# A change to a kernel

A Trainium2 kernel in Tile for eight cores. Each change is traced through the code before it is run; then its result is given, and at the end why.

## The inputs

From the reference program:

~~~python
D_MODEL = 1024
BATCH = 1
SEQ = 256
DEPTH = 2
HEAD_DIM = 64
ROPE_THETA = 10000.0
Q_BLOCK = 128
NORM_EPS = 1e-6
NEG_INF = -1e30
NSA_HEADS = 8
NSA_GROUPS = 2
NSA_HPG = NSA_HEADS // NSA_GROUPS
CMP_LEN = 32
CMP_STRIDE = 16
CMP_HIDDEN = 256
SEL_LEN = 64
SEL_TOPN = 16
WINDOW = 512
FORCE_SCORE = 1e4
RET_HEADS = 4
RET_QK_DIM = 64
RET_V_DIM = 128
RET_CHUNK = 128
FOX_HEADS = 8
D_FF = 2816
N_EXPERTS = 8
TOP_K = 2
D_FF_EXPERT = 3584
N_DENSE = (DEPTH + 1) // 2
N_MOE = DEPTH // 2
NSA_Q = NSA_HEADS * HEAD_DIM
NSA_KV = NSA_GROUPS * HEAD_DIM
RET_QK = RET_HEADS * RET_QK_DIM
RET_V = RET_HEADS * RET_V_DIM
FOX_W = FOX_HEADS * HEAD_DIM
IN_SPLITS = (NSA_Q, NSA_KV, NSA_KV, NSA_KV, NSA_KV, NSA_KV, NSA_KV, 3 * NSA_HEADS,
             RET_QK, RET_QK, RET_V, RET_V,
             FOX_W, FOX_W, FOX_W, FOX_HEADS,
             3 * D_MODEL)
D_IN = sum(IN_SPLITS)
kernel_name = 'hybrid_nsa_retention_fox_moe_block'
_drawn_inputs = setup_float32
def setup_float32(seed: int = 0) -> dict:
    key = jax.random.key(0)
    keys = iter(jax.random.split(key, 32))
    def nrm(shape, scale):
        return jax.random.normal(next(keys), shape, jnp.float32) * scale
    D = D_MODEL
    L_dh = CMP_LEN * HEAD_DIM
    return {
        'x': nrm((BATCH, SEQ, D), 1.0),
        'c': nrm((BATCH, D), 1.0),
        'ada_w': nrm((DEPTH, D, 6 * D), 0.5 * D ** -0.5),
        'ada_b': nrm((DEPTH, 6 * D), 0.02),
        'norm_mix': 1.0 + nrm((DEPTH, D), 0.02),
        'norm_ffn': 1.0 + nrm((DEPTH, D), 0.02),
        'w_in': nrm((DEPTH, D, D_IN), D ** -0.5),
        'cmp_k_pe': nrm((DEPTH, CMP_LEN, HEAD_DIM), 0.1),
        'cmp_k_w1': nrm((DEPTH, L_dh, CMP_HIDDEN), L_dh ** -0.5),
        'cmp_k_w2': nrm((DEPTH, CMP_HIDDEN, HEAD_DIM), CMP_HIDDEN ** -0.5),
        'cmp_v_pe': nrm((DEPTH, CMP_LEN, HEAD_DIM), 0.1),
        'cmp_v_w1': nrm((DEPTH, L_dh, CMP_HIDDEN), L_dh ** -0.5),
        'cmp_v_w2': nrm((DEPTH, CMP_HIDDEN, HEAD_DIM), CMP_HIDDEN ** -0.5),
        'fox_f_bias': 3.0 + nrm((DEPTH, FOX_HEADS), 0.5),
        'w_read_nsa': nrm((DEPTH, NSA_Q, D), NSA_Q ** -0.5),
        'w_read_ret': nrm((DEPTH, RET_V, D), RET_V ** -0.5),
        'w_read_fox': nrm((DEPTH, FOX_W, D), FOX_W ** -0.5),
        'w_out': nrm((DEPTH, D, D), D ** -0.5),
        'ffn_w1': nrm((N_DENSE, D, D_FF), D ** -0.5),
        'ffn_w3': nrm((N_DENSE, D, D_FF), D ** -0.5),
        'ffn_w2': nrm((N_DENSE, D_FF, D), D_FF ** -0.5),
        'router_w': nrm((N_MOE, D, N_EXPERTS), D ** -0.5),
        'moe_w1': nrm((N_MOE, N_EXPERTS, D, D_FF_EXPERT), D ** -0.5),
        'moe_w3': nrm((N_MOE, N_EXPERTS, D, D_FF_EXPERT), D ** -0.5),
        'moe_w2': nrm((N_MOE, N_EXPERTS, D_FF_EXPERT, D), D_FF_EXPERT ** -0.5),
        'final_norm': 1.0 + nrm((D,), 0.02),
    }
def setup_float32(seed=0):
    import zlib
    import numpy as np
    out = dict(_drawn_inputs(seed))
    spreads = {}
    factors = {'norm_mix': 4.91,
     'norm_ffn': 3.58,
     'cmp_k_pe': 8.0,
     'cmp_k_w2': 2.843,
     'cmp_v_pe': 6.912,
     'final_norm': 2.804}
    for name, (base, spread) in spreads.items():
        noise = np.random.default_rng([zlib.crc32(name.encode()), seed]).standard_normal(out[name].shape)
        drawn = base * np.exp(spread * noise) if base else spread * noise
        out[name] = __import__('jax').numpy.asarray(drawn.astype(out[name].dtype))
    for name, factor in factors.items():
        out[name] = (out[name] * factor).astype(out[name].dtype)
    return out
def setup_inputs():
    return {k: jnp.asarray(v).astype(jnp.bfloat16) for k, v in setup_float32(0).items()}
~~~

## The kernel

This version passes the check below. Parts that the changes do not touch are left out, as marked.

~~~python
import math
import numpy as np
import ml_dtypes
import concourse.bass as bass
from concourse import mybir
BF = mybir.dt.bfloat16
F32 = mybir.dt.float32
H = mybir.dt.float16
U16 = mybir.dt.uint16
ALU = mybir.AluOpType
ACTF = mybir.ActivationFunctionType
AX = mybir.AxisListType
AXES = ("core_a", "core_b", "hbm")
GROUPS = [list(range(8))]
EPS = 1e-6
NEG = -1e30
TMW = 352
CAP = 96
NX = 2
NCH = 14
PW = 262
def input_shard_spec():
# ... lines 23 to 44 left out
def _tables():
# ... lines 46 to 66 left out
    ang = np.arange(256, dtype=np.float64)[None, :] * np.tile(inv, 4)[:, None]
# ... lines 68 to 86 left out
def kernel(tc, ins, outs):
    nc = tc.nc
    pe, dve, act, pool, sp = nc.tensor, nc.vector, nc.scalar, nc.gpsimd, nc.sync
    T = {k: nc.inline_tensor(v, name="tab_" + k) for k, v in _tables().items()}
    pid = nc.partition_id()
    SYNC = mybir.DependencyInfo(mybir.DependencyClass.Sync, mybir.DependencyReason.DATA)
    ORDERED = {pe.engine, dve.engine, act.engine}
# ... lines 94 to 99 left out
    ):
# ... lines 101 to 103 left out
        def load(out, in_, k=None):
# ... lines 105 to 113 left out
            for a in range(k1):
                y = slice(a * sh[1] // k1, (a + 1) * sh[1] // k1)
                for b in range(k2):
# ... lines 117 to 125 left out
                    for j, tj in reversed(_chain):
                        if acc >= pace[0]:
                            tc.add_manual_dep(i.ins, j.ins.name, SYNC, reason="pace")
# ... lines 129 to 131 left out
        CB = 12288
        OFF = {"ada": 0, "f13": CB, "f2": 23552}
# ... lines 134 to 138 left out
        RING = (o_ + 31) // 32 * 32
        assert RING >= 5 * CB
        def wt(nm, shape, l):
            return rp.tile(shape, BF, name=f"{nm}_{l}", offset=OFF[nm])
        def PS(dt=F32):
            _cnt[0] += 1
            w = 512 if dt == F32 else 1024
            return pp.tile([128, w], dt, name=f"ps{_cnt[0]}", tag="ps")
        def mm(out, lhsT, rhs, start, stop):
            return pe.matmul(out, lhsT=lhsT, rhs=rhs, start=start, stop=stop)
        def warm(n, after=None):
            p = PS()
            for _ in range(n):
                if after is None:
                    mm(p[:, 0:256], identb, identb_t[:, 2:4, :], True, True)
                else:
                    mm(p[:, 0:256], identb, after, True, True)
        def tt_(name="t"):
            return tp.tile([128, 257], F32, name=name, tag="t", bufs=4)
        def rab(name="rab"):
            return tp.tile([128, 256], F32, name=name, tag="rab", bufs=4)
        rows = cp.tile([32, 128], BF, name="rows")
        rowp = cp.tile([64, 128], BF, name="rowp")
        ada = [None, None]
        def load_ada(l):
            w = wt("ada", [128, 8, 768], l)
            for h in range(2):
                load(
                    w[:, :, h * 384 : (h + 1) * 384],
                    ins["ada_w"][l, :, h * 384 : (h + 1) * 384].rearrange("(k p) f -> p k f", p=128),
                    None if l else 1,
                )
            ada[l] = w
        load_ada(0)
        act.dma_start(out=rows[0:8, :], in_=ins["c"][0, :].rearrange("(k p) -> k p", p=128))
        identb_t = cp.tile([128, 4, 128], BF, name="cbt")
# ... lines 175 to 180 left out
        xs = cp.tile([128, 2, 128], BF, name="xs")
        act.dma_start(out=xs[:], in_=ins["x"][0].rearrange("(j p) d -> p j d", p=128))
        colsb = cp.tile([128, 64], BF, name="colsb")
        nhalf = cp.tile([128, 2], F32, name="nhalf")
        pool.memset(nhalf[:], -0.5)
        tanh0 = cp.tile([128, 2], F32, name="tanh0")
        act.activation(tanh0[:], nhalf[:], ACTF.Tanh)
        identf = cp.tile([128, 128], F32, name="identf")
        identh_t = cp.tile([128, 128], H, name="identh")
        identh = identh_t[:]
        Rmf = cp.tile([128, 128], F32, name="Rmf")
        cs = cp.tile([128, 4, 256], F32, name="cs")
        U = cp.tile([128, 256], H, name="U")
        iota1 = cp.tile([128, 256], H, name="iota1")
        cmt = cp.tile([128, 2, 16], F32, name="cm")
        dec = cp.tile([128, 256], F32, name="dec")
        fb = cp.tile([128, 2], BF, name="fb")
        rw = cp.tile([128, 8], BF, name="rw")
        def load_tables():
            load(cs[:, 0:2], T["cs"][:, :, :])
            pool.tensor_copy(cs[0:64, 2:4], cs[0:64, 0:2])
            pool.memset(cs[64:128, 2], 1.0)
            pool.memset(cs[64:128, 3], 0.0)
            load(Rmf[:], T["Rm"][:, :])
        def load_tables2():
            load(cmt[:], T["cm"][:, :, :])
            load(identh_t[:], T["ch"][:, :])
            load(U[:], T["U"][:, :])
            for l in range(2):
                for q, nm in enumerate(("cmp_k_pe", "cmp_v_pe")):
                    b = l * 32 + q * 16
                    load(rowp[b : b + 16, :], ins[nm][l].rearrange("(j h) d -> j (h d)", h=2))
            load(fb[:], ins["fox_f_bias"][:, :].rearrange("l o -> o l").to_broadcast([128, 2]))
            load(dec[:], T["dec"][bass.ds(pid * 128, 128), :])
        zero = cp.tile([1, 128], BF, name="zero")
        pool.memset(zero[:], 0.0)
        rt = PS(BF)
        pe.transpose(rt[:, 0:25], rows[0:25, :], identb[0:25, 0:25])
        cols = cp.tile([128, 25], F32, name="cols")
# ... lines 220 to 223 left out
        xT = ap.tile([128, 256], F32, name="xT", tag="xT", bufs=2)
        dve.tensor_copy(xT[:], xp[:, 0:256])
        th = tp.tile([128, 8], F32, name="thc")
        act.activation(th[:], cols[:, 0:8], ACTF.Tanh, scale=0.5)
        sc2 = tp.tile([128, 8], F32, name="sc2")
        dve.scalar_tensor_tensor(sc2[:], in0=th[:], scalar=1.0, in1=cols[:, 0:8], op0=ALU.add, op1=ALU.mult)
        scb = cp.tile([128, 8], H, name="scb")
        dve.tensor_scalar(scb[:], in0=sc2[:], scalar1=0.5, scalar2=None, op0=ALU.mult)
        _ag = [0]
        def allgather(mine, w, pool_=None, tag=None, bufs=1):
            _ag[0] += 1
            ev = (pool_ or ap).tile([128, 8, w], H, name=f"ev{_ag[0]}", tag=tag or f"ev{_ag[0]}", bufs=bufs)
            with tc.collective(replica_groups=GROUPS, shared_outs=[ev[:]], sems=1) as cc:
                (recv,) = cc.sems
                inc = cc.remote_dma_broadcast_einops(
                    ev[:].bitcast(U16), mine.bitcast(U16), remote_sem=recv, repeat="R p f -> S p R f"
                )
                cc.wait_inc(recv, inc, acquire=[ev[:]])
            return ev
        mods, shs = [None, None], [None, None]
        def mod_mm(l, mine):
            w = ada[l]
            p = PS()
            for j in range(6):
                for k in range(8):
                    mm(p[:, j : j + 1], w[:, k, j * 128 : (j + 1) * 128], scb[:, k : k + 1], k == 0, k == 7)
            dve.tensor_tensor(mine.bitcast(F32), in0=p[:, 0:6], in1=cols[:, 8 + 6 * l : 14 + 6 * l], op=ALU.add)
        def mod_fin(l, ev):
            g = cp.tile([128, 48], F32, name="modg")
            dve.tensor_copy(g[:].rearrange("p (r c) -> p r c", c=6), ev.bitcast(F32))
            m = cp.tile([128, 8], F32, name=f"mod{l}")
# ... lines 255 to 259 left out
            sh = cp.tile([128, 2, 8], H, name=f"sh{l}")
            dve.tensor_copy(sh[:, 0, :], g[:, 0:8])
            dve.tensor_tensor(sh[:, 1, :], in0=g[:, 0:8], in1=sh[:, 0, :], op=ALU.subtract)
            sh2 = cp.tile([128, 8], F32, name=f"shf{l}")
            dve.tensor_copy(sh2[:], g[:, 24:32])
            mods[l], shs[l] = m, (sh, sh2)
        modp = cp.tile([128, 12], H, name="modp")
# ... lines 267 to 269 left out
        def send_x(x, gsc, sh, low=False, route=False):
            w = PW + 48 if route else PW + 258 if low else PW
            pay = ap.tile([128, w], H, name=f"pay{_ag[0]}", tag="pay")
            sq = tp.tile([128, 256], BF, name="sq")
            act.activation(sq[:], x[:], ACTF.Square, scale=1.0 / 32)
            dve.tensor_scalar(pay[:, 0:256], in0=x[:], scalar1=gsc, scalar2=None, op0=ALU.mult)
            if route:
                yl = tp.tile([128, 258], H, name="yl")
                dve.scalar_tensor_tensor(yl[:, 0:256], in0=x[:], scalar=gsc, in1=pay[:, 0:256], op0=ALU.mult, op1=ALU.subtract)
            elif low:
                dve.scalar_tensor_tensor(pay[:, PW : PW + 256], in0=x[:], scalar=gsc, in1=pay[:, 0:256], op0=ALU.mult, op1=ALU.subtract)
            if sh is not None:
                pool.tensor_copy(pay[:, 256:257], sh)
                if route:
                    pool.tensor_tensor(yl[:, 256:257], in0=sh, in1=pay[:, 256:257], op=ALU.subtract)
                elif low:
                    pool.tensor_tensor(pay[:, PW + 256 : PW + 257], in0=sh, in1=pay[:, 256:257], op=ALU.subtract)
                    pool.memset(pay[:, PW + 257 : PW + 258], 0.0)
            else:
                pool.memset(pay[:, 256:257], 0.0)
            pool.memset(pay[:, 257:258], 0.0)
            p = PS()
            for j in range(2):
                mm(p[:, j : j + 1], sq[:, j * 128 : (j + 1) * 128], onesb[:, 0:1], True, True)
            dve.tensor_scalar(pay[:, 258:262].bitcast(F32), in0=p[:, 0:2], scalar1=EPS / 8, scalar2=None, op0=ALU.add)
            if route:
                p = PS()
                for j in range(3):
                    for q, y in enumerate((pay, yl)):
                        c = slice(j * 128, (j + 1) * 128)
                        mm(p[:, j * 8 : j * 8 + 8], y[:, c] if j < 2 else y[:, 256:257].to_broadcast([128, 128]), rw[:], q == 0, q == 1)
                act.copy(pay[:, PW : PW + 48].bitcast(F32), p[:, 0:24])
            last[0] = pay
            return allgather(pay[:], w, tag="evx" if low and not route else "evo")
        def get_rstd(ev):
            ss = tp.tile([128, 2], F32, name="ss")
            dve.tensor_reduce(
                ss[:], in_=ev[:, :, 258:262].bitcast(F32).rearrange("p r j -> p j r"), axis=AX.X, op=ALU.add
            )
            r = tp.tile([128, 2], F32, name="rstd", bufs=2)
            pool.tensor_tensor(r[:], in0=ss[:], in1=nhalf[:], op=ALU.pow)
            return r
        def rstd_row(r):
            p = PS()
            for j in range(2):
                mm(p[:, j * 128 : (j + 1) * 128], r[:, j : j + 1].to_broadcast([128, 128]), identf[:], True, True)
            rx = tp.tile([128, 257], F32, name="rx")
            pool.memset(rx[:, 256:257], 1.0)
            act.copy(rx[:, 0:256], p[:, 0:256])
            return rx
        W = {}
# ... lines 321 to 324 left out
            def new(nm, n):
                W[nm] = wt(nm, [128, 8, n], l)
                return W[nm]
            def ld(w, c, s, n):
                load(w[:, :, c : c + n], src[l, :, s].rearrange("(k p) f -> p k f", p=128))
# ... lines 330 to 382 left out
        def mixing(l, ev, x, m):
            w = dict(W)
            sh = shs[l][0]
            TM = w["TM"]
            def wcol(nm, c=0):
                return lambda k: w[nm][:, k, c : c + 128]
            def proj(lhs, low=False, lo=0):
                p = PS()
                for k in range(8):
                    mm(p[lo:128, 0:257], lhs(k), ev[:, k, 0:257], k == 0, k == 7 and not low)
                if low:
                    for k in range(8):
                        mm(p[lo:128, 0:257], lhs(k), ev[:, k, PW : PW + 257], False, k == 7)
                return p
            def evac(p, rx, lo=0):
                t = tt_()
                dve.tensor_tensor(t[lo:128], in0=p[lo:128, 0:257], in1=rx[lo:128], op=ALU.mult)
                return t
            half = bass.ds((pid % 2) * 128, 128)
            def tmbias():
                bp = PS()
                for k in range(8):
                    mm(bp[:, 0:TMW], sh[:, 0, k : k + 1].to_broadcast([128, 128]), TM[:, k, :], k == 0, False)
                    mm(bp[:, 320:TMW], sh[:, 1, k : k + 1].to_broadcast([128, 128]), TM[:, k, 320:TMW], False, k == 7)
                b = tp.tile([128, TMW], F32, name="btm")
                act.copy(b[:], bp[:, 0:TMW])
                return b
            r = get_rstd(ev)
            vt = ap.tile([128, 2, 320], H, name=f"vt{l}", tag="vt")
            zg = tp.tile([128, 2, 32], F32, name="zg")
            def tmproj(j):
                p = PS()
                for k in range(8):
                    mm(p[:, 0:TMW], ev[:, k, j * 128 : (j + 1) * 128], TM[:, k, :], k == 0, False)
                    mm(p[:, 320:TMW], ev[:, k, PW + j * 128 : PW + (j + 1) * 128], TM[:, k, 320:TMW], False, k == 7)
                return p
            def zgate(j, p):
                dve.scalar_tensor_tensor(
                    zg[:, j, :], in0=p[:, 320:352], scalar=r[:, j : j + 1], in1=bias_tm[:, 320:352], op0=ALU.mult, op1=ALU.add
                )
            def vtok(j, p):
                dve.scalar_tensor_tensor(
                    vt[:, j, :], in0=p[:, 0:320], scalar=r[:, j : j + 1], in1=bias_tm[:, 0:320], op0=ALU.mult, op1=ALU.add
                )
            def rot(t, z):
                p = PS()
                mm(p[z, 0:257], Rmf[z, z], t[z, :], True, True)
                return p
            def rope_a(t, c, z):
                a = rab("ra")
                act.activation(a[z], t[z, 0:256], ACTF.Identity, bias=t[z, 256:257])
                pool.tensor_tensor(a[z], in0=a[z], in1=cs[z, c, :], op=ALU.mult)
                return a
            def rope_s(p, z):
                rbs = tp.tile([128, 1], F32, name="rbs", bufs=2)
                act.copy(rbs[z], p[z, 256:257])
                return rbs
            def rope_b(p, rbs, c, z):
                b = rab("rb")
                dve.scalar_tensor_tensor(b[z], in0=p[z, 0:256], scalar=rbs[z], in1=cs[z, c + 1, :], op0=ALU.add, op1=ALU.mult)
                return b
            def rope_o(a, b, nm, eng, z):
                o = tp.tile([128, 256], F32, name="q" + nm)
                eng.tensor_tensor(o[z], in0=a[z], in1=b[z], op=ALU.add)
                return o
            al, hi_ = slice(0, 128), slice(64, 128)
            def split(dst, src, n):
                dve.tensor_copy(dst[:, :, 0:n], src)
                dve.tensor_tensor(dst[:, :, n : 2 * n], in0=src, in1=dst[:, :, 0:n], op=ALU.subtract)
            def pairs(src, h0, nm, eng):
                x2 = tp.tile([128, 2, 256], H, name="x2" + nm)
# ... lines 454 to 462 left out
                else:
                    eng.tensor_tensor(x2[oth, 1, 1:256], in0=src[z, 1:256], in1=x2[own, 0, 0:255], op=ALU.subtract)
                    first = tp.tile([128, 1], H, name="first")
# ... lines 466 to 468 left out
            def hid_bias():
                p = PS()
                for q in range(2):
                    o_ = l * 32 + q * 16
                    for j in range(16):
                        mm(p[q * 64 : q * 64 + 64, 0:1], w["kv1"][:, q, j, :], colsb[:, o_ + j : o_ + j + 1], j == 0, j == 15)
                b = tp.tile([128, 1], F32, name="hbias")
                act.copy(b[:], p[:, 0:1])
                return b
            def hid_mm(h, x2, q):
                for j in range(16):
                    mm(h[q * 64 : q * 64 + 64, 0:30], w["kv1"][:, q, j, :], x2[:, :, 2 * j : 2 * j + 225 : 16], j == 0, j == 15)
            def hid_a(h, hb_):
                lo = tp.tile([128, 15], F32, name="cl")
                act.copy(lo[:], h[:, 15:30])
                hv = tp.tile([128, 15], F32, name="ch")
                dve.scalar_tensor_tensor(hv[:], in0=h[:, 0:15], scalar=hb_[:], in1=lo[:], op0=ALU.add, op1=ALU.add)
                t = tp.tile([128, 15], F32, name="ct")
                act.activation(t[:], hv[:], ACTF.Tanh, scale=0.5)
                return hv, t
            def hid_b(hv, t):
                u = tp.tile([128, 15], F32, name="cu")
                dve.scalar_tensor_tensor(u[:], in0=t[:], scalar=1.0, in1=hv[:], op0=ALU.add, op1=ALU.mult)
                s = tp.tile([128, 30], H, name="cs")
                dve.tensor_scalar(s[:, 0:15], in0=u[:], scalar1=0.5, scalar2=None, op0=ALU.mult)
                dve.scalar_tensor_tensor(s[:, 15:30], in0=u[:], scalar=0.5, in1=s[:, 0:15], op0=ALU.mult, op1=ALU.subtract)
                return allgather(s[:], 30, tp, "evc")
            def scores(q, k, fox=False):
                S = PS()
                mm(S[:, 0:128], q[:, 0:128], k[:, 0:128], True, False)
                mm(S[:, 128:384], q[:, 128:256], k[:, 0:256], False, False)
                if fox:
                    for h in range(2):
                        mm(S[:, 0:128], lneg[:, h, 0:1].to_broadcast([128, 128]), U[:, 0:128], False, False)
                        mm(S[:, 128:384], lneg[:, h, 0:1].to_broadcast([128, 128]), U[:, 0:256], False, False)
                        mm(S[:, 256:384], lneg[:, h, 1:2].to_broadcast([128, 128]), U[:, 0:128], False, False)
                mm(S[:, 0:128], identb, cmask, False, False)
                mm(S[:, 256:384], identb, cmask, False, True)
                return S
            def smax(S):
                mx = tp.tile([128, 2], F32, name="mx", bufs=2)
                dve.reduce_max(mx[:, 0:1], in_=S[:, 0:128], axis=AX.X)
                dve.reduce_max(mx[:, 1:2], in_=S[:, 128:384], axis=AX.X)
                nm = tp.tile([128, 2], F32, name="nm", bufs=2)
                dve.tensor_scalar(nm[:], in0=mx[:], scalar1=-0.125, scalar2=None, op0=ALU.mult)
                return nm
            def sexp(S, nm):
                P = tp.tile([128, 384], H, name="P", bufs=3)
                sm = tp.tile([128, 2], F32, name="sm", bufs=3)
                act.activation(P[:, 0:128], S[:, 0:128], ACTF.Exp, bias=nm[:, 0:1], scale=0.125, accum_out=sm[:, 0:1])
                act.activation(P[:, 128:384], S[:, 128:384], ACTF.Exp, bias=nm[:, 1:2], scale=0.125, accum_out=sm[:, 1:2])
                return P, sm
            def diag(sm, g, eng=dve):
                rc = tp.tile([128, 2], F32, name="rc", bufs=2)
                dve.reciprocal(rc[:], sm[:])
                if g is not None:
                    rg_ = tp.tile([128, 2], F32, name="rgt", bufs=2)
                    eng.tensor_tensor(rg_[:], in0=rc[:], in1=gate[:, :, g], op=ALU.mult)
                    rc = rg_
                D = tp.tile([128, 2, 128], H, name="D", bufs=2)
                for j in range(2):
                    eng.tensor_scalar(D[:, j, :], in0=identh, scalar1=rc[:, j : j + 1], scalar2=None, op0=ALU.mult)
                return D
            def ptrans(P, D):
                PT = PS()
                mm(PT[:, 0:128], P[:, 0:128], D[:, 0, :], True, True)
                mm(PT[:, 128:256], P[:, 128:256], D[:, 1, :], True, True)
                mm(PT[:, 256:384], P[:, 256:384], D[:, 1, :], True, True)
                return PT
            def ptcopy(PT):
                pt = tp.tile([128, 384], H, name="pt", bufs=2)
                act.copy(pt[:], PT[:, 0:384])
                return pt
            def values(pt, v, O, first, last):
                mm(O[:, 0:256], v[:, 0, :], pt[:, 0:256], first, False)
                mm(O[:, 128:256], v[:, 1, :], pt[:, 256:384], False, last)
# ... lines 545 to 565 left out
            bk = pairs(kv, 0, "k", dve)
            bv = pairs(kv, 64, "v", pool)
            sA = rope_s(rA, al)
            zgate(0, pT0)
# ... lines 570 to 592 left out
            fz = tp.tile([128, 2], F32, name="fz")
# ... lines 594 to 596 left out
            fabs = tp.tile([128, 2], F32, name="fabs")
            dve.scalar_tensor_tensor(fabs[:], in0=fz[:], scalar=-1.0, in1=fz[:], op0=ALU.mult, op1=ALU.max)
            gz = tp.tile([128, 2, 3], F32, name="gz")
# ... lines 600 to 602 left out
            gth = tp.tile([128, 2, 3], F32, name="gth")
            fe = tp.tile([128, 2], F32, name="fe")
            act.activation(fe[:], fabs[:], ACTF.Exp, scale=-1.0)
            act.activation(gth[:], gz[:], ACTF.Tanh, scale=0.5)
            fl = tp.tile([128, 2], F32, name="fl")
            act.activation(fl[:], fe[:], ACTF.Ln, bias=1.0)
            fmin = tp.tile([128, 2], F32, name="fmin")
# ... lines 610 to 616 left out
            aE = tp.tile([128, 128], F32, name="aE")
# ... lines 618 to 620 left out
            fd = tp.tile([128, 2], F32, name="fd")
            dve.tensor_tensor(fd[:], in0=fl[:], in1=fmin[:], op=ALU.subtract)
            ln8 = tp.tile([128, 2], F32, name="ln8")
            dve.tensor_scalar(ln8[:], in0=fd[:], scalar1=8.0, scalar2=None, op0=ALU.mult)
            lneg = tp.tile([128, 2, 2], H, name="lneg")
            dve.tensor_copy(lneg[:, 0, :], ln8[:])
            dve.tensor_tensor(lneg[:, 1, :], in0=ln8[:], in1=lneg[:, 0, :], op=ALU.subtract)
            gate = tp.tile([128, 2, 3], F32, name="gate")
            dve.tensor_scalar(gate[:], in0=gth[:], scalar1=0.5, scalar2=0.5, op0=ALU.mult, op1=ALU.add)
            gate0 = tp.tile([128, 2], F32, name="gate0")
            dve.tensor_tensor(gate0[:], in0=gate[:, :, 0], in1=cmt[:, :, 15], op=ALU.mult)
            Sfox = scores(qA[64:128], kB[64:128], fox=True)
            Dsel = diag(Psel[1], 1, pool)
            tC = evac(pC, rx)
            rC = rot(tC, al)
# ... lines 636 to 644 left out
            bE = tp.tile([128, 128], F32, name="bE")
            dve.scalar_tensor_tensor(bE[hi_], in0=rE[hi_, half], scalar=sE[hi_], in1=cs[hi_, 1, half], op0=ALU.add, op1=ALU.mult)
            qE = tp.tile([128, 128], F32, name="qE")
            dve.tensor_tensor(qE[hi_], in0=aE[hi_], in1=bE[hi_], op=ALU.add)
            pF = proj(wcol("RG"))
            kvg = tp.tile([128, 4, 30], H, name="kvg")
# ... lines 651 to 662 left out
            I = PS()
# ... lines 664 to 666 left out
            kc = tp.tile([64, 15], F32, name="kc")
            dve.tensor_copy(kc[:], kcp[0:64, 0:15])
            tF = evac(pF, rx)
            hb = tp.tile([128, 1], F32, name="hb", bufs=2)
            dve.tensor_scalar(hb[:], in0=tF[:, 256:257], scalar1=0.5, scalar2=None, op0=ALU.mult)
            zF = tp.tile([128, 128], F32, name="zF")
            dve.tensor_scalar(zF[:], in0=tF[:, half], scalar1=0.5, scalar2=hb[:], op0=ALU.mult, op1=ALU.add)
            vc = tp.tile([15, 64], H, name="vc")
            act.copy(vc[:], vcp[0:15, 0:64])
            im = tp.tile([128, 256], H, name="im")
            dve.tensor_tensor(im[:], in0=I[:, 0:256], in1=dec[:], op=ALU.mult)
            Sc = PS()
            for j in range(2):
                mm(Sc[:, j * 16 : j * 16 + 15], qA[0:64, j * 128 : (j + 1) * 128], kc[:], True, True)
            Pwin = sexp(Swin, mwin)
            On = PS()
            values(ptsel, vt[:, :, 0:64], On[0:64], True, False)
            o = PS()
            for kh in range(2):
                mm(o[:, 0:128], im[:, kh * 128 : kh * 128 + 128], vt[:, kh, 192:320], kh == 0, kh == 1)
            Of = PS()
            values(ptfox, vt[:, :, 128:192], Of[64:128], True, True)
            Dwin = diag(Pwin[1], 2)
            PTwin = ptrans(Pwin[0], Dwin)
            ptwin = ptcopy(PTwin)
            pM = [PS() for _ in range(3)]
            def gproj(a, b):
                for i in range(a, b):
                    j, k = divmod(i, 8)
                    mm(pM[j][:, 0:257], w["MG"][:, k, j * 128 : j * 128 + 128], ev[:, k, 0:257], k == 0, k == 7)
            gproj(0, 12)
            sc = tp.tile([128, 2, 15], F32, name="sc")
            dve.tensor_tensor(sc[:], in0=Sc[:, 0:32].rearrange("p (j n) -> p j n", n=16)[:, :, 0:15], in1=cmt[:, :, 0:15], op=ALU.add)
            cmx = tp.tile([128, 2], F32, name="cmx")
            dve.reduce_max(cmx[:], in_=sc[:], axis=AX.X)
            sd = tp.tile([128, 2, 15], F32, name="sd")
            dve.tensor_tensor(sd[:], in0=sc[:], in1=cmx[:].unsqueeze(2).to_broadcast([128, 2, 15]), op=ALU.subtract)
            Pc = tp.tile([128, 2, 15], F32, name="Pc")
            act.activation(Pc[:], sd[:], ACTF.Exp, scale=0.125)
            st = tp.tile([128, 6], F32, name="bst")
            dve.bn_stats(st[:], o[:, 0:128])
            mv = tp.tile([128, 2], F32, name="mv")
            dve.bn_aggr(mv[:], st[:])
            ve = tp.tile([128, 1], F32, name="ve")
            dve.tensor_scalar(ve[:], in0=mv[:, 1:2], scalar1=EPS, scalar2=None, op0=ALU.add)
            rs = tp.tile([128, 1], F32, name="rrs")
            pool.tensor_tensor(rs[:], in0=ve[:], in1=nhalf[:, 0:1], op=ALU.pow)
            csm = tp.tile([128, 2], F32, name="csm")
            dve.reduce_sum(csm[:], in_=Pc[:], axis=AX.X)
            crc = tp.tile([128, 2], F32, name="crc")
            dve.reciprocal(crc[:], csm[:])
            crv = tp.tile([128, 2], F32, name="crv")
            dve.tensor_tensor(crv[:], in0=crc[:], in1=gate0[:], op=ALU.mult)
            Pn = tp.tile([128, 2, 15], H, name="Pn")
            dve.tensor_tensor(Pn[:], in0=Pc[:], in1=crv[:].unsqueeze(2).to_broadcast([128, 2, 15]), op=ALU.mult)
            PTc = PS()
            for j in range(2):
                mm(PTc[0:15, j * 128 : (j + 1) * 128], Pn[:, j, :], identh, True, True)
            ptc = tp.tile([15, 256], H, name="ptc")
            dve.tensor_copy(ptc[:], PTc[0:15, 0:256])
            values(ptwin, vt[:, :, 64:128], On[0:64], False, False)
            pay = ap.tile([128, 384], H, name=f"payo{l}", tag="payo")
            hF = tp.tile([128, 128], F32, name="hF")
            act.copy(pay[64:128, 0:256], Of[64:128, 0:256])
            act.activation(hF[:], zF[:], ACTF.Tanh)
            oc = tp.tile([128, 128], H, name="oc")
            dve.tensor_scalar(oc[:], in0=o[:, 0:128], scalar1=mv[:, 0:1], scalar2=rs[:], op0=ALU.subtract, op1=ALU.mult)
            mm(On[0:64, 0:256], vc[:], ptc[:], False, True)
            OrT = PS()
            mm(OrT[:, 0:128], oc[:], identh, True, True)
            sF = tp.tile([128, 128], F32, name="sF")
            dve.scalar_tensor_tensor(sF[:], in0=hF[:], scalar=1.0, in1=zF[:], op0=ALU.add, op1=ALU.mult)
            act.copy(pay[0:64, 0:256], On[0:64, 0:256])
            dve.tensor_tensor(pay[:, 256:384], in0=OrT[:, 0:128], in1=sF[:], op=ALU.mult)
            evo = allgather(pay[:], 384, tag="evo")
            gproj(12, 24)
            mg = ap.tile([128, 256], H, name=f"mgd{l}", tag="mgd")
            warm(18)
            G = tp.tile([128, 3, 256], F32, name="G")
            for j in range(3):
                t = evac(pM[j], rx)
                hb = tp.tile([128, 1], F32, name="hb", bufs=2)
                dve.tensor_scalar(hb[:], in0=t[:, 256:257], scalar1=0.5, scalar2=None, op0=ALU.mult)
                act.activation(G[:, j, :], t[:, 0:256], ACTF.Tanh, bias=hb[:], scale=0.5)
                if j:
                    dve.tensor_scalar(G[:, j - 1, :], in0=G[:, j - 1, :], scalar1=0.5, scalar2=0.5, op0=ALU.mult, op1=ALU.add)
            dve.tensor_scalar(G[:, 2, :], in0=G[:, 2, :], scalar1=0.5, scalar2=0.5, op0=ALU.mult, op1=ALU.add)
            rd, rr_w, wo = w["rd"], w["rr"], w["wo"]
            parts = []
            for j, (lo, hi) in enumerate(((0, 64), (0, 0), (64, 128))):
                p = PS()
                if j == 1:
                    for h in range(4):
                        mm(p[:, 0:256], rr_w[:, h, :], evo[:, 2 * h : 2 * h + 2, 256:384], h == 0, h == 3)
                else:
                    for h in range(8):
                        mm(p[:, 0:256], rd[lo:hi, h, :], evo[lo:hi, h, 0:256], h == 0, h == 7)
                q = rab("mgp")
                dve.tensor_tensor(q[:], in0=p[:, 0:256], in1=G[:, j, :], op=ALU.mult)
                parts.append(q)
                if j == 1:
                    s01 = rab("s01")
                    dve.tensor_tensor(s01[:], in0=parts[0][:], in1=parts[1][:], op=ALU.add)
            dve.tensor_tensor(mg[:, 0:256], in0=s01[:], in1=parts[2][:], op=ALU.add)
            evm = allgather(mg[:], 256, tag="e4", bufs=3)
            warm(24)
            p = PS()
            for k in range(8):
                mm(p[:, 0:256], wo[:, k, :], evm[:, k, 0:256], k == 0, k == 7)
            xn = ap.tile([128, 256], F32, name=f"xm{l}", tag="xT", bufs=2)
            dve.scalar_tensor_tensor(xn[:], in0=p[:, 0:256], scalar=m[:, 2:3], in1=x[:], op0=ALU.mult, op1=ALU.add)
            return xn
        load_in(0)
        load_read(0)
        m = mods[0]
        ev = send_x(xT, m[:, 6:7], m[:, 0:1], True)
        f13 = wt("f13", [128, 8, 2, 352], 0)
        for q in range(2):
            load(f13[:, :, q, :], ins["ffn_w1" if q == 0 else "ffn_w3"][0].rearrange("(k p) f -> p k f", p=128))
        pace[0] = 2400
        load_ada(1)
        f2 = wt("f2", [128, 8, 3, 128], 0)
        w2v = ins["ffn_w2"][0].rearrange("(r u) f -> u r f", u=352)
        for t in range(3):
            n = 128 if t < 2 else 96
            load(f2[0:n, :, t, :], w2v[t * 128 : t * 128 + n])
        with tc.manual_schedule(engines=ORDERED):
            x1 = mixing(0, ev, xT, m)
        ev = send_x(x1, m[:, 7:8], m[:, 3:4])
        load_in(1)
        load_read(1)
        load(iota1[:], T["io"][:, :])
        load(rw[:], ins["router_w"][0])
        w13v = [ins[n][0, 0].rearrange("(k p) f -> p k f", p=128) for n in ("moe_w1", "moe_w3")]
        w2m = ins["moe_w2"][0, 0].rearrange("(t p) f -> p t f", p=128)
        def load_chunk(off, c):
            w1 = rp.tile([128, 2, 8, 256], BF, name=f"mc1_{c}", offset=off)
            w2 = rp.tile([128, 2, 1024], BF, name=f"mc2_{c}", offset=off + 8192)
            for q in range(2):
                load(w1[:, q], w13v[q][:, :, c * 256 : c * 256 + 256])
            load(w2[:], w2m[:, 2 * c : 2 * c + 2, :])
            return w1, w2
        NR = 5
        slots = [RING + i * CB for i in range(NR)] + [i * CB for i in range(5)]
        pace[0] = 4000
        chunks = [load_chunk(slots[c], c) for c in range(NR)]
        pace[0] = 2400
        chunks += [load_chunk(slots[NR], NR)]
        with tc.manual_schedule(engines=ORDERED):
            warm(22)
            r = get_rstd(ev)
            evu = [ap.tile([128, 8, 268 if t == 2 else 256], H, name=f"evu{t}", tag="e4", bufs=3) for t in range(3)]
            us = [ap.tile([128, 268 if t == 2 else 256], H, name=f"fu{t}") for t in range(3)]
            pool.memset(us[2][96:128], 0.0)
            def fmm(t, q):
                n = 128 if t < 2 else 96
                p = PS()
                for k in range(8):
                    mm(p[0:n, 0:257], f13[:, k, q, t * 128 : t * 128 + n], ev[:, k, 0:257], k == 0, k == 7)
                return p
            def fev(p, n):
                s = tt_("ft")
                dve.tensor_tensor(s[0:n], in0=p[0:n, 0:257], in1=rx[0:n], op=ALU.mult)
                return s
            def ffin(t, n, z, h, s):
                dve.scalar_tensor_tensor(h[0:n], in0=h[0:n], scalar=1.0, in1=z[0:n], op0=ALU.add, op1=ALU.mult)
                dve.scalar_tensor_tensor(us[t][0:n, 0:256], in0=s[0:n, 0:256], scalar=s[0:n, 256:257], in1=h[0:n], op0=ALU.add, op1=ALU.mult)
            pend = None
            for t in range(3):
                n = 128 if t < 2 else 96
                p = fmm(t, 0)
                if t == 0:
                    rx = rstd_row(r)
                s = fev(p, n)
                hb = tp.tile([128, 1], F32, name="hb", bufs=2)
                dve.tensor_scalar(hb[0:n], in0=s[0:n, 256:257], scalar1=0.5, scalar2=None, op0=ALU.mult)
                z = rab("fz")
                act.activation(z[0:n], s[0:n, 0:256], ACTF.Identity, bias=hb[0:n], scale=0.5)
                h = rab("fh")
                act.activation(h[0:n], z[0:n], ACTF.Tanh)
                if pend is not None:
                    ffin(*pend)
                pend = (t, n, z, h, fev(fmm(t, 1), n))
            ffin(*pend)
            mod_mm(1, us[2][:, 256:268])
            with tc.collective(replica_groups=GROUPS, shared_outs=[e[:] for e in evu], sems=3) as cc:
                incs = [
                    cc.remote_dma_broadcast_einops(
                        e[:].bitcast(U16), u[:].bitcast(U16), remote_sem=sm_, repeat="R p f -> S p R f"
                    )
                    for e, u, sm_ in zip(evu, us, cc.sems)
                ]
                for e, sm_, inc in zip(evu, cc.sems, incs):
                    cc.wait_inc(sm_, inc, acquire=[e[:]])
            warm(12)
            mod_fin(1, evu[2][:, :, 256:268])
            p = PS()
            for t in range(3):
                n = 128 if t < 2 else 96
                for k in range(8):
                    mm(p[:, 0:256], f2[0:n, k, t, :], evu[t][0:n, k, 0:256], t == 0 and k == 0, t == 2 and k == 7)
            x2 = ap.tile([128, 256], F32, name="x2", tag="xT", bufs=2)
            dve.scalar_tensor_tensor(x2[:], in0=p[:, 0:256], scalar=m[:, 5:6], in1=x1[:], op0=ALU.mult, op1=ALU.add)
        chunks += [load_chunk(slots[NR + 1], NR + 1)]
        m = mods[1]
        ev = send_x(x2, m[:, 6:7], m[:, 0:1], True)
        with tc.manual_schedule(engines=ORDERED):
            x3 = mixing(1, ev, x2, m)
        ev = send_x(x3, m[:, 7:8], m[:, 3:4], True, True)
        pace[0] = 4000
        chunks += [load_chunk(slots[c], c) for c in range(NR + 2, 10)]
        chunks += [load_chunk(slots[c - 10], c) for c in range(10, NCH)]
        ht = ap.tile([128, 2, 1024], H, name="ht", tag="e4", bufs=3)
        for j in range(2):
            p = PS(H)
            for k in range(8):
                pe.transpose(p[:, k * 128 : (k + 1) * 128], ev[:, k, j * 128 : (j + 1) * 128], identh)
            act.copy(ht[:, j, :], p[:])
        r = get_rstd(ev)
        lsum = tp.tile([128, 24], F32, name="lsum")
        dve.tensor_reduce(lsum[:], in_=ev[:, :, PW : PW + 48].bitcast(F32).rearrange("p r j -> p j r"), axis=AX.X, op=ALU.add)
        gw = tp.tile([128, 2], F32, name="gw")
        mk = tp.tile([128, 2], H, name="mk")
        mkf = tp.tile([128, 2], F32, name="mkf")
        for j in range(2):
            lg = tp.tile([128, 8], F32, name="lg", bufs=2)
            dve.scalar_tensor_tensor(
                lg[:], in0=lsum[:, j * 8 : j * 8 + 8], scalar=r[:, j : j + 1], in1=lsum[:, 16:24], op0=ALU.mult, op1=ALU.add
            )
            m8 = tp.tile([128, 8], F32, name="m8", bufs=2)
            dve.max(m8[:], lg[:])
            own = lg[:, bass.ds(pid, 1)]
            dve.tensor_tensor(mkf[:, j : j + 1], in0=own, in1=m8[:, 1:2], op=ALU.is_ge)
            dd = tp.tile([128, 2], F32, name="dd", bufs=2)
            dve.tensor_tensor(dd[:, 0:1], in0=own, in1=m8[:, 0:1], op=ALU.subtract)
            dve.tensor_tensor(dd[:, 1:2], in0=m8[:, 1:2], in1=m8[:, 0:1], op=ALU.subtract)
            ee = tp.tile([128, 2], F32, name="ee", bufs=2)
            act.activation(ee[:], dd[:], ACTF.Exp)
            de = tp.tile([128, 1], F32, name="de", bufs=2)
            dve.tensor_scalar(de[:], in0=ee[:, 1:2], scalar1=1.0, scalar2=None, op0=ALU.add)
            r8 = tp.tile([128, 1], F32, name="r8", bufs=2)
            dve.reciprocal(r8[:], de[:])
            em = tp.tile([128, 1], F32, name="em", bufs=2)
            dve.tensor_tensor(em[:], in0=ee[:, 0:1], in1=mkf[:, j : j + 1], op=ALU.mult)
            dve.tensor_tensor(gw[:, j : j + 1], in0=em[:], in1=r8[:], op=ALU.mult)
        dve.tensor_copy(mk[:], mkf[:])
        mr = tp.tile([128, 2], F32, name="mr")
        dve.tensor_tensor(mr[:], in0=mkf[:], in1=r[:], op=ALU.mult)
        pc = PS()
        mm(pc[:, 0:1], U[:, 0:128], mk[:, 0:1], True, True)
        mm(pc[:, 1:2], U[:, 128:256], mk[:, 0:1], True, False)
        mm(pc[:, 1:2], U[:, 0:128], mk[:, 1:2], False, True)
        mm(pc[:, 2:3], U[:, 128:256], mk[:, 0:1], True, False)
        mm(pc[:, 2:3], U[:, 128:256], mk[:, 1:2], False, True)
        pos = tp.tile([128, 3], F32, name="pos")
        dve.tensor_copy(pos[:], pc[:, 0:3])
        cnti = tp.tile([128, 1], mybir.dt.int32, name="cnti")
        dve.tensor_copy(cnti[:], pos[:, 2:3])
        Dg = tp.tile([128, 2, 128], H, name="Dg")
        for j in range(2):
            dve.tensor_scalar(Dg[:, j, :], in0=identh, scalar1=gw[:, j : j + 1], scalar2=None, op0=ALU.mult)
        sh2 = shs[1][1]
        x3s = ap.tile([128, 2, 256], H, name="x3s")
        pool.tensor_copy(x3s[:, 0, :], x3[:])
        pool.tensor_tensor(x3s[:, 1, :], in0=x3[:], in1=x3s[:, 0, :], op=ALU.subtract)
        Dg2 = tp.tile([128, 128], H, name="Dg2")
        pool.tensor_scalar(Dg2[:], in0=identh, scalar1=m[:, 5:6], scalar2=None, op0=ALU.mult)
        fp_ = PS()
        mm(fp_[:, 0:128], cols[:, 24:25].to_broadcast([128, 128]), identf[:], True, True)
        fnb = tp.tile([128, 128], F32, name="fnb")
        act.copy(fnb[:], fp_[:, 0:128])
        part = ap.tile([128, 8, 256], H, name="part", tag="e4", bufs=3)
        def gather(s0, n):
            def onehot(f):
                sel = tp.tile([128, 2, CAP], H, name="sel", tag="sel", bufs=2)
                for j in range(2):
                    dve.tensor_scalar(
                        sel[:, j, 0:n], in0=iota1[:, bass.ds(s0, n)], scalar1=pos[:, j : j + 1], scalar2=f[:, j : j + 1],
                        op0=ALU.is_equal, op1=ALU.mult,
                    )
                return sel
            sel = onehot(mr)
            hg = tp.tile([128, 8, CAP], H, name="hg", tag="hg")
            for q in range(2):
                p = PS()
                for k in range(4):
                    for j in range(2):
                        kk = 4 * q + k
                        mm(p[:, k * n : (k + 1) * n], ht[:, j, kk * 128 : (kk + 1) * 128], sel[:, j, 0:n], j == 0, j == 1)
                dve.tensor_tensor(
                    hg[:, 4 * q : 4 * q + 4, 0:n],
                    in0=p[:, 0 : 4 * n].rearrange("p (k n) -> p k n", n=n),
                    in1=sh2[:, 4 * q : 4 * q + 4].unsqueeze(2).to_broadcast([128, 4, n]),
                    op=ALU.add,
                )
            sel = onehot(mkf)
            sp_ = PS()
            for j in range(2):
                mm(sp_[0:n, j * 128 : (j + 1) * 128], sel[:, j, 0:n], Dg[:, j, :], True, True)
            sg = tp.tile([128, 256], H, name="sg", tag="sg")
            act.copy(sg[0:n], sp_[0:n, 0:256])
            return hg, sg
        def up(n, hg, w1):
            p = PS()
            for q in range(2):
                for t in range(2):
                    o_ = (2 * q + t) * n
                    for k in range(8):
                        mm(p[:, o_ : o_ + n], w1[:, q, k, t * 128 : t * 128 + 128], hg[:, k, 0:n], k == 0, k == 7)
            h = tp.tile([128, 2 * CAP], F32, name="eh", tag="eh", bufs=2)
            act.activation(h[:, 0 : 2 * n], p[:, 0 : 2 * n], ACTF.Silu)
            u = tp.tile([128, 2, CAP], H, name="eu", tag="eu", bufs=2)
            dve.tensor_tensor(
                u[:, :, 0:n], in0=p[:, 2 * n : 4 * n].rearrange("p (t n) -> p t n", n=n),
                in1=h[:, 0 : 2 * n].rearrange("p (t n) -> p t n", n=n), op=ALU.mult,
            )
            return u
        def down(n, acc, u, w2, first, last):
            if first:
                for d in range(2):
                    mm(acc[d][:, 0 : 4 * n], zero[0:1], identb_t[0:1, :, 0:n], True, False)
            for k in range(8):
                o_ = acc[k // 4][:, (k % 4) * n : (k % 4) * n + n]
                for t in range(2):
                    mm(o_, w2[:, t, k * 128 : (k + 1) * 128], u[:, t, 0:n], False, last and t == 1 and k % 4 == 3)
        def scatter(n, sg, acc, first):
            od = tp.tile([128, 2, 4 * CAP], H, name="od", tag="hg")
            act.copy(od[:, 0, 0 : 4 * n], acc[0][:, 0 : 4 * n])
            dve.tensor_copy(od[:, 1, 0 : 4 * n], acc[1][:, 0 : 4 * n])
            ob = ap.tile([128, 1024], H, name="ob", tag="evo")
            for q in range(2):
                p = PS(H)
                for k in range(4):
                    pe.transpose(p[0:n, k * 128 : (k + 1) * 128], od[:, q, k * n : (k + 1) * n], identh)
                if q == 0:
                    act.copy(ob[0:n, 0:512], p[0:n, 0:512])
                else:
                    dve.tensor_copy(ob[0:n, 512:1024], p[0:n, 0:512])
            for q in range(4):
                p = PS()
                for k in range(2):
                    kk = 2 * q + k
                    mm(p[:, k * 256 : (k + 1) * 256], ob[0:n, kk * 128 : (kk + 1) * 128], sg[0:n], True, True)
                dst = part[:, 2 * q : 2 * q + 2, :]
                src = p[:].rearrange("p (k c) -> p k c", k=2)
                if not first:
                    dve.tensor_tensor(dst, in0=src, in1=dst, op=ALU.add)
                elif q % 2 == 0:
                    act.copy(dst, src)
                else:
                    dve.tensor_copy(dst, src)
        hg, sg = gather(0, CAP)
        acc = [PS(), PS()]
        prev = None
        for c in range(NCH):
            u = up(CAP, hg, chunks[c][0])
            if prev is not None:
                down(CAP, acc, prev[0], prev[1], c == 1, False)
            prev = (u, chunks[c][1])
        down(CAP, acc, prev[0], prev[1], False, True)
        scatter(CAP, sg, acc, True)
        count = nc.values_load(cnti[0:1, 0:1], min_val=0, max_val=256)
        with tc.If(count > CAP):
            n = (256 - CAP) // NX
            with tc.For_i(0, NX, 1) as b:
                hg, sg = gather(b * n + CAP, n)
                accx = rp.tile([128, 2, 512], F32, name="accx", offset=slots[4])
                pool.memset(accx[:], 0.0)
                with tc.For_i(0, NCH, 1) as i:
                    w1 = rp.tile([128, 2, 8, 256], BF, name="mx1", offset=slots[0])
                    w2 = rp.tile([128, 2, 1024], BF, name="mx2", offset=slots[0] + 8192)
                    for q in range(2):
                        sp.dma_start(out=w1[:, q], in_=w13v[q][:, :, bass.ds(i * 256, 256)])
                    sp.dma_start(out=w2[:], in_=w2m[:, bass.ds(i * 2, 2), :])
                    accp = [PS(), PS()]
                    down(n, accp, up(n, hg, w1), w2, True, True)
                    for d in range(2):
                        dve.tensor_tensor(accx[:, d, 0 : 4 * n], in0=accp[d][:, 0 : 4 * n], in1=accx[:, d, 0 : 4 * n], op=ALU.add)
                scatter(n, sg, [accx[:, d] for d in range(2)], False)
        red = ap.tile([128, 8, 256], H, name="red", tag="e4", bufs=3)
        with tc.collective(replica_groups=GROUPS, shared_outs=[red[:]], sems=1) as cc:
            (recv,) = cc.sems
            inc = cc.remote_dma_broadcast_einops(red[:], part[:], remote_sem=recv, rearrange="R P S F -> S P R F")
            cc.wait_inc(recv, inc, acquire=[red[:]])
        fin = [PS(), PS()]
        for j in range(2):
            for q in range(2):
                mm(fin[j][:, 0:128], x3s[:, q, j * 128 : (j + 1) * 128], identh, q == 0, False)
        warm(8)
        pay = ap.tile([128, 260], H, name="payf", tag="pay")
        for j in range(2):
            jc = slice(j * 128, (j + 1) * 128)
            p = fin[j][:, 0:128]
            for k in range(8):
                mm(p, red[:, k, jc], Dg2[:], False, k == 7)
            sq = tp.tile([128, 128], F32, name="sqf", tag="sq")
            act.activation(sq[:], p, ACTF.Square, scale=1.0 / 32, accum_out=pay[:, 256 + 2 * j : 258 + 2 * j].bitcast(F32))
            dve.tensor_scalar(
                pay[:, 256 + 2 * j : 258 + 2 * j].bitcast(F32), in0=pay[:, 256 + 2 * j : 258 + 2 * j].bitcast(F32),
                scalar1=EPS / 8, scalar2=None, op0=ALU.add,
            )
            dve.tensor_tensor(pay[:, jc], in0=p, in1=fnb[:], op=ALU.mult)
        ev = allgather(pay[:], 260, tag="evo")
        ss = tp.tile([128, 2], F32, name="ss")
        dve.tensor_reduce(ss[:], in_=ev[:, :, 256:260].bitcast(F32).rearrange("p r j -> p j r"), axis=AX.X, op=ALU.add)
        r = tp.tile([128, 2], F32, name="rstd", bufs=2)
        pool.tensor_tensor(r[:], in0=ss[:], in1=nhalf[:], op=ALU.pow)
        o = ap.tile([128, 2, 1024], BF, name="o", tag="evx")
        for j in range(2):
            ov = o[:, j, :].rearrange("p (r d) -> p r d", r=8)
            iv = ev[:, :, j * 128 : (j + 1) * 128]
            act.activation(ov[:, 0:3], iv[:, 0:3], ACTF.Copy, scale=r[:, j : j + 1])
            dve.tensor_scalar(ov[:, 3:8], in0=iv[:, 3:8], scalar1=r[:, j : j + 1], scalar2=None, op0=ALU.mult)
            (sp, act)[j].dma_start(out=outs[0][0, j * 128 : (j + 1) * 128, :], in_=o[:, j, :])
~~~

## The check

Each version is built for the chip and then run in the instruction-level simulator with its race detector on. The run must end, and the outputs must be finite and agree with the reference within bounds. A version can fail by a data race, a semaphore race, a deadlock, NaN or inf, wrong values, a read of memory that it has not written, or a refusal by the build. The simulator fills memory that was never written with NaN and refuses most reads of bytes that still belong to an earlier tile. Tile gives a tile its slot at its first write; tiles of one tag take their slots in the order in which the code first writes them, while other ready work may be reordered; a deadlock over slots is found when the kernel is built.

## Change 1, to the kernel above

~~~diff
--- before.py
+++ after.py
@@ -873,8 +873,9 @@
         with tc.manual_schedule(engines=ORDERED):
             x3 = mixing(1, ev, x2, m)
         ev = send_x(x3, m[:, 7:8], m[:, 3:4], True, True)
+        chunks += [load_chunk(slots[c], c) for c in range(NR + 2, 9)]
         pace[0] = 4000
-        chunks += [load_chunk(slots[c], c) for c in range(NR + 2, 10)]
+        chunks += [load_chunk(slots[9], 9)]
         chunks += [load_chunk(slots[c - 10], c) for c in range(10, NCH)]
         ht = ap.tile([128, 2, 1024], H, name="ht", tag="e4", bufs=3)
         for j in range(2):
@@ -1061,16 +1062,12 @@
                 mm(p, red[:, k, jc], Dg2[:], False, k == 7)
             sq = tp.tile([128, 128], F32, name="sqf", tag="sq")
             act.activation(sq[:], p, ACTF.Square, scale=1.0 / 32, accum_out=pay[:, 256 + 2 * j : 258 + 2 * j].bitcast(F32))
-            dve.tensor_scalar(
-                pay[:, 256 + 2 * j : 258 + 2 * j].bitcast(F32), in0=pay[:, 256 + 2 * j : 258 + 2 * j].bitcast(F32),
-                scalar1=EPS / 8, scalar2=None, op0=ALU.add,
-            )
             dve.tensor_tensor(pay[:, jc], in0=p, in1=fnb[:], op=ALU.mult)
         ev = allgather(pay[:], 260, tag="evo")
         ss = tp.tile([128, 2], F32, name="ss")
         dve.tensor_reduce(ss[:], in_=ev[:, :, 256:260].bitcast(F32).rearrange("p r j -> p j r"), axis=AX.X, op=ALU.add)
         r = tp.tile([128, 2], F32, name="rstd", bufs=2)
-        pool.tensor_tensor(r[:], in0=ss[:], in1=nhalf[:], op=ALU.pow)
+        pool.tensor_scalar(r[:], in0=ss[:], scalar1=EPS, scalar2=-0.5, op0=ALU.add, op1=ALU.pow)
         o = ap.tile([128, 2, 1024], BF, name="o", tag="evx")
         for j in range(2):
             ov = o[:, j, :].rearrange("p (r d) -> p r d", r=8)
~~~

### Trace

1. Hunks in order.
 - Hunk 1 splits the chunk loads. `load_chunk(slots[c], c) for c in range(NR + 2, 9)` now runs before `pace[0] = 4000`, and chunk 9 loads after it. It touches the `rp` pool at fixed offsets and the pacing edges.
 - Hunk 2a removes the two `dve.tensor_scalar` adds of `EPS / 8` on `pay[:, 256 + 2*j : 258 + 2*j]`.
 - Hunk 2b replaces the Pool `tensor_tensor` pow against `nhalf` by `pool.tensor_scalar(r[:], in0=ss[:], scalar1=EPS, scalar2=-0.5, op0=ALU.add, op1=ALU.pow)`.

2. Chunk indices. With `NR = 5`, `chunks` receives 0..4, then 5 (`slots[NR]`), then 6 (`slots[NR + 1]`). `range(7, 9)` gives 7 and 8, the next line gives 9, and `range(10, 14)` gives 10..13. The total is 14 = `NCH`, in list order, so `chunks[c]` in the expert loop still names the right weights.

3. Offsets. `slots[7] = 2*12288 = 24576`, `slots[8] = 36864`, `slots[9] = 49152`, and chunks 10..13 reuse `slots[0..3]` at `RING`. Each call passes the same offset and name (`mc1_7`, `mc2_7` and so on) as before. No tile grows or moves, so no space sum is needed.

4. Pacing. The value in force before the hunk is 2400, set before chunk 5 was loaded, and no printed line changes it until here. Chunks 7 and 8 therefore run with 2400 instead of 4000; chunk 9 onward keeps 4000. The helper `load` is partly left out, so the unit of `acc` is not settled. What is printed walks `reversed(_chain)` and, when `acc >= pace[0]`, adds `tc.add_manual_dep(i.ins, j.ins.name, SYNC, reason="pace")`.

5. Can the smaller threshold close a wait cycle? The walk goes backward over the chain, so a lower threshold is met at a more recent entry that was still traced earlier. The edge runs from an older load to a newer one. Chunk 7 may wait for a load such as chunk 6 or an earlier one, and those are issued ahead of it in the same code order. None of them depends on chunk 7. The loads that reuse slots, 10..13, still come after 9, and their releases come from `up` and `down` on chunks 0..3, which read nothing of chunks 7..9. No cycle appears in the printed lines.

6. Could the weight region be overwritten early? Chunks 7 and 8 cover bytes 24576 to 49152 of the ring, where `mixing(1)` tiles from `wt` lie. Both loads still stand after `x3 = mixing(1, ev, x2, m)`, and the rp-pool tiles carry release dependencies. The pacing edge only adds a wait to those, so the overlap is still ordered.

7. Removed add. `act.activation(sq[:], p, ACTF.Square, scale=1.0 / 32, accum_out=...)` writes `pay` columns 256:258 for j=0 and 258:260 for j=1 as one fp32 each. Before the change VectorE rewrote those words. Now ScalarE is their last writer, and `allgather(pay[:], 260, ...)` is the next reader. Are all 260 columns written? `dve.tensor_tensor(pay[:, jc], ...)` fills 0:128 and 128:256, and the accumulator outputs fill the last four. Nothing is left unwritten.

8. Is the send ordered behind the ScalarE writer? The allgather reads `mine`, a tile with recorded accessors, so it needs both the VectorE and the ScalarE tick. `send_x` already sends a payload whose last columns come from `act.copy` and others from VectorE and Pool. The removed instructions carried no explicit wait, and `Square` and the multiply that read the same `fin[j]` bank remain paired as before, with tracked bank ordering.

9. Arithmetic. Previously each core added EPS/8, and eight cores sum to EPS. Now `tensor_reduce` sums eight raw partials, each a square sum over 128 features times 1/1024, giving the mean over 1024. Then `(ss + EPS) ** -0.5` is formed. The two agree apart from fp32 rounding. `op0` is the add and `op1` the pow, so the order is correct.

10. Operand legality. `ss` and `r` are fp32 SBUF `[128, 2]`; Pool touches no PSUM. Pool already runs `tensor_scalar` for `Dg2` and `ALU.pow` in `get_rstd`. A two-op immediate form with pow on Pool is not printed elsewhere, and the Trainium skill does not say whether it is refused. Each Pool core reads its own partitions of `ss`, written by VectorE and ordered as a cross-engine dependency. `nhalf` keeps other users.

11. Forecast. No fault is met in the printed code. The riskiest new access is the allgather reading accumulator words last written by ScalarE; `allgather(pay[:], 260, tag="evo")` names the same tile and so orders it. The remaining doubts are the pow immediate on Pool and the unseen part of `load`. The version should pass.

Verdict before the run: it passes the check (chance of passing: 86 in 100).

### Result

The version was refused by the build.

~~~text
AssertionError: tensor_scalar on nc.gpsimd: op0=add and op1=pow must each be one of bypass, add, subtract, mult, max, min, is_equal, is_gt, is_ge, is_le, is_lt, the Pool engine's TENSOR_SCALAR op set (neuron-cc: NCC_IXCG966 "Instruction engine check failed (Pool)"; a bit-vector op pair is a Vector-engine-only form there, NCC_IBIR766). not_equal and the bit-vector ops run on nc.vector.tensor_scalar; divide, pow, mod and abs_max on neither engine's tensor_scalar
~~~

## Trying a fix

The message refuses a `tensor_scalar` on `nc.gpsimd` whose `op0=add` and `op1=pow` must each belong to the listed Pool set; add is in it, pow is not. The line that change 1 wrote, `pool.tensor_scalar(r[:], in0=ss[:], scalar1=EPS, scalar2=-0.5, op0=ALU.add, op1=ALU.pow)`, is the only printed one with that pair. Step 10 left this form as a doubt and took `get_rstd` as support, but that function takes its power with `tensor_tensor` against `nhalf`. VectorE's `tensor_scalar` has no pow either, by the same message. A repair can add `EPS` once to the gathered sum in `ss`, then raise it with `pool.tensor_tensor` and `nhalf`. Restoring `EPS / 8` before the send would undo the change's aim. No other printed `tensor_scalar` uses pow.

~~~diff
--- before.py
+++ after.py
@@ -1068,5 +1068,6 @@
         dve.tensor_reduce(ss[:], in_=ev[:, :, 256:260].bitcast(F32).rearrange("p r j -> p j r"), axis=AX.X, op=ALU.add)
         r = tp.tile([128, 2], F32, name="rstd", bufs=2)
-        pool.tensor_scalar(r[:], in0=ss[:], scalar1=EPS, scalar2=-0.5, op0=ALU.add, op1=ALU.pow)
+        dve.tensor_scalar(ss[:], in0=ss[:], scalar1=EPS, scalar2=None, op0=ALU.add)
+        pool.tensor_tensor(r[:], in0=ss[:], in1=nhalf[:], op=ALU.pow)
         o = ap.tile([128, 2, 1024], BF, name="o", tag="evx")
         for j in range(2):
~~~

Both forms are already printed and accepted: `ve` is made by a VectorE add of `EPS`, and `get_rstd` takes the power on Pool. `nhalf` is [128, 2], like `ss`. The in-place add allocates nothing and has tracked dependencies before and behind it. The remaining risk is a fault that the refusal hid, either in the earlier pacing of chunks 7 and 8, whose helper is partly left out, or in sending the ScalarE accumulator words directly. Both look ordered. Chance of passing: 88 in 100.

The patched version passed the check.

The run confirms that the refusal is gone and that adding `EPS` after the gather keeps the values within bounds, though the patched version was not run on a chip. The patch cures the fault for the check. It gives up only the fusion of add and power into one instruction. The removal of the two adds before the send stays. Hunk 1 passes together with the rest; no run tested it alone.

## Why change 1 failed

An op is accepted or refused per instruction and per engine; the message is the source of that rule. Before the change, the final norm kept to it: VectorE did the additions, with `EPS / 8` on each core, and the power was a Pool `tensor_tensor` that read -0.5 from `nhalf`. The operands, fp32 SBUF tiles of two columns, are not what the build objects to.

On a chip. The build refuses this version, so no program exists and nothing reaches a chip.

The trace in hindsight. Step 10 met the deciding place and left it as a doubt. It said that Pool "already runs `tensor_scalar` for `Dg2` and `ALU.pow` in `get_rstd`", and joined two different instructions into support for a third. The `Dg2` line uses `op0=ALU.mult`. The step admitted that pow with an immediate on Pool is printed nowhere else, yet passed it. Step 11 then called the `allgather` read the riskiest new access and forecast a pass; the line that the build refused was the pow.

The printed kernel before the change gave a warning. `nhalf` is filled by `pool.memset(nhalf[:], -0.5)`, and every pow printed there reads its exponent from it, in `get_rstd`, in `rs` and in the final `r`, although an immediate would be simpler. That pointed to the risk without proving it; the op set itself stands in the message.

Step 9's arithmetic holds, and the patched version rests on it: it adds `EPS` once, to the sum over eight cores. Steps 2 and 3 recount correctly. Step 6 is loose about what lies under chunks 7 and 8: `slots[7]` and `slots[8]` lie below `RING`, and chunk 7 begins at 24576, inside the bytes of `f2`, which start at 23552. The offsets of the tiles that `mixing(1)` reads are set in lines left out. Its conclusion that the overlap stays ordered agrees with the passing run, in which hunk 1 stands unchanged.

To carry over. When a change folds an add and a pow into one `tensor_scalar`, check each op against that instruction's own op set on that engine; pow being accepted in a Pool `tensor_tensor` does not carry over.
